# A change to a kernel

A Trainium2 kernel in Tile. Each change is traced through the code before it is run; then its result is given, and at the end why.

## The inputs

From the reference program:

~~~python
D_MODEL = 1024
BATCH = 1
SEQ = 256
DEPTH = 2
HEAD_DIM = 64
A_HEADS = 6
A_WIDTH = A_HEADS * HEAD_DIM
B_Q_HEADS = 6
B_KV_HEADS = 2
B_WIDTH = B_Q_HEADS * HEAD_DIM
B_KV_WIDTH = B_KV_HEADS * HEAD_DIM
C_HEADS = 4
C_WIDTH = C_HEADS * HEAD_DIM
D_MIX = A_WIDTH + B_WIDTH + C_WIDTH
IN_SPLITS = (3 * A_WIDTH, A_WIDTH, 2 * A_HEADS, 2 * A_HEADS,
             B_WIDTH, B_KV_WIDTH, B_KV_WIDTH,
             2 * C_WIDTH, C_WIDTH, C_WIDTH, C_WIDTH)
D_IN = sum(IN_SPLITS)
CONV_K = 5
GDN_CHUNK = 64
HGRN_CHUNK = 64
Q_BLOCK = 128
GRID_W = 64
ROPE_AXIS_DIM = HEAD_DIM // 2
ROPE_THETA = 10000.0
MEM_TOKENS = 256
X_HEADS = 4
X_HEAD_DIM = D_MODEL // X_HEADS
D_FF = 2816
N_EXPERTS = 8
TOP_K = 2
D_FF_EXPERT = 3584
MOE_BLOCK = 128
N_DENSE = (DEPTH + 1) // 2
N_MOE = DEPTH // 2
DN_ALPHA = (2 * DEPTH) ** 0.25
DN_BETA = (8 * DEPTH) ** -0.25
LN_EPS = 1e-5
RMS_EPS = 1e-6
kernel_name = 'hybrid_parallel_heads_deepnorm_encoder'
~~~

The reference program's inputs, by name, type and shape:

~~~text
x: float32 [1, 256, 1024]
mem: float32 [1, 256, 1024]
w_in: float32 [2, 1024, 3480]
conv_w: float32 [2, 5, 1152]
gdn_a_log: float32 [2, 2, 6]
gdn_dt_bias: float32 [2, 2, 6]
gdn_norm_w: float32 [2, 64]
q_norm_w: float32 [2, 64]
k_norm_w: float32 [2, 64]
hgrn_lb_logits: float32 [2, 256]
hgrn_norm_w: float32 [2, 64]
w_out: float32 [2, 1024, 1024]
ln1_g: float32 [2, 1024]
ln1_b: float32 [2, 1024]
xq: float32 [2, 1024, 1024]
xk: float32 [2, 1024, 1024]
xv: float32 [2, 1024, 1024]
xo: float32 [2, 1024, 1024]
ln2_g: float32 [2, 1024]
ln2_b: float32 [2, 1024]
ffn_wg: float32 [1, 1024, 2816]
ffn_wu: float32 [1, 1024, 2816]
ffn_wd: float32 [1, 2816, 1024]
moe_router: float32 [1, 1024, 8]
moe_wg: float32 [1, 8, 1024, 3584]
moe_wu: float32 [1, 8, 1024, 3584]
moe_wd: float32 [1, 8, 3584, 1024]
ln3_g: float32 [2, 1024]
ln3_b: float32 [2, 1024]
~~~

## The kernel

This version passes the check below. Parts that the changes do not touch are left out, as marked.

~~~python
import math
from contextlib import ExitStack, contextmanager
import numpy as np
import concourse.bass as bass
import concourse.tile as tile
from concourse import mybir
from concourse._compat import with_exitstack
F32 = mybir.dt.float32
F32R = mybir.dt.float32r
I32 = mybir.dt.int32
U32 = mybir.dt.uint32
AF = mybir.ActivationFunctionType
OP = mybir.AluOpType
AX = mybir.AxisListType
PSUM = bass.MemoryType.PSUM
P = 128
D = 1024
KT = D // P
S = 256
NH = S // P
L = 2
HD = 64
AH, AW = 6, 384
CH, CW = 4, 256
D_IN = 3480
D_FF = 2816
NE = 8
FE = 3584
XH = 4
ALPHA = (2 * L) ** 0.25
# ... lines 31 to 50 left out
XB = 2
# ... lines 52 to 57 left out
def _constants():
# ... lines 59 to 62 left out
    parts = {}
# ... lines 64 to 70 left out
    parts["iotas"] = np.tile(p[None, :], (P, 1))
    e = np.arange(NE)
    parts["lower"] = np.tile((e[None, :] < e[:, None])[None], (P, 1, 1))
# ... lines 74 to 102 left out
    st = np.stack([-sin, sin], 2).reshape(NH, P, 64).transpose(1, 0, 2)
    parts["cos"], parts["sin"] = ct, st
    for k in ("strict", "incl", "tri", "blk64", "pm", "cos", "sin", "hm", "strict32"):
        parts[k] = parts.pop(k)
    cols, where = [], {}
    at = 0
# ... lines 109 to 114 left out
def _tiles():
# ... lines 116 to 119 left out
    def down(i, n):
        return [(i, k, 2, 0, D) for k in range(0, n // P, 2)]
# ... lines 122 to 140 left out
    for name, tiles in _tiles().items():
        at = 0
# ... lines 143 to 147 left out
def tile_encoder(ctx: ExitStack, tc: tile.TileContext, a: dict, out: bass.AP, cw: dict):
    nc = tc.nc
    V, A, G, T, SY = nc.vector, nc.scalar, nc.gpsimd, nc.tensor, nc.sync
# ... lines 151 to 153 left out
    psa = ctx.enter_context(tc.tile_pool(name="psa", bufs=3, space=PSUM))
    psf = ctx.enter_context(tc.tile_pool(name="psf", bufs=1, space=PSUM))
    psb = ctx.enter_context(tc.tile_pool(name="psb", bufs=4, space=PSUM))
    A.preload_act_table_set("natural_log_exp_and_others")
    def bank(pool, tag, name, dt=F32):
        return pool.tile([P, 512], dt, name=name, tag=tag)
# ... lines 160 to 167 left out
    raws, parts, halves, last_load = [], [], [], []
    in_mixer, layer = [False], [0]
    def rotate(ring):
        ring.append(ring.pop(0))
        return ring[-1]
    @contextmanager
    def weights(name, bufs=2, side="left", ring=parts):
        with tc.tile_pool(name="W" + name, bufs=bufs, side=side, reuse_waits="tile") as pool:
# ... lines 176 to 180 left out
    cmx = cst.enter_context(tc.tile_pool(name="cmx", bufs=1, reuse_waits="tile"))
# ... lines 182 to 192 left out
    before = small("before")
# ... lines 194 to 211 left out
    rows = cmx.tile([P, L, 280], F32, name="rows")
# ... lines 213 to 253 left out
    def in_turn(i):
        e = i.ins.engine
        if e in pinned:
            tc.add_manual_dep(i.ins, pinned[e].ins.name, mybir.DependencyInfo(
                mybir.DependencyClass.NoSync, mybir.DependencyReason.DATA), reason="in_turn")
        pinned[e] = i
    def wload(name, i, k0, n0, c0, n1, late=(), whole=None):
        n = n0 * n1
        W = rotate(parts)
        raw = rotate(raws).tile([P, 2048], F32, name="wr")
        at = where[name, i, k0, n0, c0, n1]
# ... lines 265 to 268 left out
        if not late and gate[0] <= 0 < gate[0] + GATED:
            late = ln_end
# ... lines 271 to 295 left out
        raw = rotate(raws).tile([P, 2048], F32, name="wr")
        at = where[name, i, k0, n0, c0, n1]
# ... lines 298 to 309 left out
        for _ in steps:
# ... lines 311 to 313 left out
        live = list(range(len(parts)))
# ... lines 315 to 363 left out
        for hf in range(NH):
# ... lines 365 to 367 left out
    def rms_rstd(dst, ss, n, bias=None):
        A.activation(dst, ss, AF.Ln, bias=eps_b, scale=1.0 / n)
        A.activation(dst, dst, AF.Exp, scale=-0.5, bias=z_b if bias is None else bias)
# ... lines 371 to 382 left out
        A.activation(dst, src, AF.Exp, scale=-1.0)
        A.activation(dst, dst, AF.Ln, bias=1.0)
    def sigm(dst, src):
        log_sig(dst, src)
        A.activation(dst, dst, AF.Exp, scale=-1.0)
    def mixer(l, xh, xl, kctx):
        wi = ("w_in", l)
        with tc.tile_pool(name=f"mx{l}", bufs=1, reuse_waits="tile") as M, ExitStack() as mctx:
            M1 = mctx.enter_context(tc.tile_pool(name=f"mw{l}", bufs=1, reuse_waits="tile"))
            g2 = slots(M, "g2", 512, 4)
            g_ = slots(M, "a15", AW, A15)
            big = slots(M1, "big", 3 * (S + 4), XB)
# ... lines 395 to 571 left out
            def A2(k_t, v_t, beta, ef, cdp, fb, AT, U64, col_b):
# ... lines 573 to 637 left out
                for hf in range(NH):
                    po = bank(psa, "pa", "ps_o")[:, :AW].rearrange("p (h i) -> p h i", h=AH)
# ... lines 640 to 646 left out
                    first = True
                    for d in range(2):
# ... lines 649 to 651 left out
                        for e in range(2):
# ... lines 653 to 660 left out
                            V.tensor_mul(tq[rr, e::2], pq[rr],
                                         ef[rr, hf, 0, d * 6 + e:d * 6 + 6:2, None].to_broadcast([rr.stop - rr.start, 3, 64]))
                        if len(cs) == 2:
                            V.tensor_add(oa, po if first else oa, tq)
                        else:
                            rest = slice(64 - cs[0] * 64, 128 - cs[0] * 64)
                            if first:
                                V.tensor_copy(oa[rest], po[rest])
                            V.tensor_add(oa[rr], po[rr] if first else oa[rr], tq[rr])
                        first = False
# ... lines 671 to 676 left out
            zs = [g_("zs", (AH, HD)) for _ in range(NH)]
            bd = M.tile([P, NH, 24], F32, name="bd")
            def ev_z(hf, ps):
# ... lines 680 to 682 left out
                G.tensor_mul(zs[hf], zs[hf], rows[:, l, None, 24:88].to_broadcast([P, AH, HD]))
            def heads(f0):
                return proj_feat_steps(*wi, f0 * P, AW, xh, xl, lambda f, ps: ev_conv(f0 + f, ps))
# ... lines 686 to 691 left out
            pb = bank(psb, "pb", "ps_bd")
            for k in range(KT):
                T.matmul(pb[0:24, :S], wh[:, k], xh[:, k], start=k == 0, stop=False)
                T.matmul(pb[0:24, :S], wh[:, k], xl[:, k], start=False, stop=False)
                T.matmul(pb[0:24, :S], wl[:, k], xh[:, k], start=False, stop=k == KT - 1)
            bdT = g2("bdT", (S,))
            A.activation(bdT[0:24], pb[0:24, :S], AF.Copy)
            pb = bank(psb, "pb", "ps_bt")[:, :NH * 24].rearrange("p (h c) -> p h c", h=NH)
            for hf in range(NH):
                T.transpose(pb[:, hf], bdT[0:24, hf * P:hf * P + P], ident[0:24, 0:24])
            A.activation(bd, pb, AF.Copy)
# ... lines 703 to 708 left out
            sg = [c2("sg", (2, CW)) for _ in range(NH)]
            qc = c2("qc", (2, S))
            def ev_q(f, ps):
                sgm = g2("sgm", (S,))
                sigm(sgm, ps)
                V.scalar_tensor_tensor(qc[:, f], sgm, 0.125, ps, op0=OP.mult, op1=OP.mult)
# ... lines 715 to 727 left out
            qk = [M.tile([P, 8, HD], F32, name="qk", bufs=2) for _ in range(NH)]
            wst.close()
            hst = mctx.enter_context(ExitStack())
            halves.append(hst.enter_context(tc.tile_pool(name=f"wh{l}", bufs=2, side="right", reuse_waits="tile")))
            M2 = mctx.enter_context(tc.tile_pool(name=f"my{l}", bufs=1, reuse_waits="tile"))
            oc = [M.tile([P, 3, S], F32, name="oc", tag="kvs", bufs=2).rearrange("p f t -> p (f t)")[:, :CW]
                  .rearrange("p (h d) -> p h d", h=CH) for _ in range(NH)]
            def fill():
                yield from proj_tok_steps(*wi, 3 * AW, AW, xh, xl, ev_z, (qbank, fbank))
                yield from proj_tok_steps(
# ... lines 738 to 740 left out
            run(mixer_c(l, M, big, c2, g2, M2, sg, qc, ci, cg, oc))
            a2 += (A1c(*a1[3:]), col_b)
            raws.remove(KX)
            kx = KX.tile([P, 2048], F32, name="wr").rearrange("p (k t) -> p k t", k=KT)
# ... lines 745 to 752 left out
            ME = (wst if l == L - 1 else kctx).enter_context(
                tc.tile_pool(name=f"me{l}", bufs=1, side="right", reuse_waits="tile"))
# ... lines 755 to 757 left out
            vx = kv.tile([P, NH, D], F32, name="vx")
            def more():
                for i in ks:
                    yield (i - KF) / (1.25 - KF)
                for i in memory_v(l, 0, *mem, vx):
                    yield (1 - KF + i / 4) / (1.25 - KF)
# ... lines 764 to 766 left out
    def memory(parts):
        mr = rotate(raws).tile([P, 2048], F32, name="wr").rearrange("p (k t) -> p k t", k=KT)
        SY.dma_start(mr, a["memT"].rearrange("(k p) t -> p k t", p=P))
        for k0 in (0, 4):
            evac_split(*(t[:, k0:k0 + 4] for t in (*parts, mr)))
        return parts
    def memory_k(l, memh, meml, kx):
        n = 0
        for _ in proj_feat_steps("xk", l, 0, D, memh, meml, lambda f, ps: A.activation(kx[:, f], ps, AF.Copy), fbank):
            n += 1
            yield n / 64
    def memory_v(l, c, memh, meml, vx, banks=None):
        n = 0
        for _ in proj_tok_steps("xv", l, c * 512, 512, memh, meml,
                                lambda hf, ps: A.activation(vx[:, hf, c * 512:c * 512 + 512], ps, AF.Copy), banks):
            n += 1
            yield n / 16
    def head_norm(M, o, nh, gate, tag):
# ... lines 785 to 787 left out
        V.tensor_reduce(ss[:, 0], sq, axis=AX.X, op=OP.add)
        rms_rstd(ss[:, 1], ss[:, 0], HD)
        V.tensor_mul(o, o, ss[:, 1, :, None].to_broadcast([P, nh, HD]))
        V.tensor_mul(o, o, gate)
    def softmax_rows(M, ps, n, scale, pt):
        st = M.tile([P, 3, n], F32, name="sm", bufs=3)
        V.tensor_reduce(st[:, 0], ps, axis=AX.X, op=OP.max)
        V.tensor_scalar(st[:, 0], st[:, 0], -scale, None, op0=OP.mult)
        for i in range(n):
            A.activation(pt[:, i], ps[:, i], AF.Exp, scale=scale, bias=st[:, 0, i:i + 1], accum_out=st[:, 1, i:i + 1])
        V.reciprocal(st[:, 2], st[:, 1])
        for i in range(n):
            V.tensor_scalar(pt[:, i], pt[:, i], st[:, 2, i:i + 1], None, op0=OP.mult)
    def mixer_b(l, M, g_, qk, vb, mh, ml):
        qkT = [M.tile([P, 2, S], F32, name="qkT", bufs=2) for _ in range(2)]
        for hf in range(NH):
# ... lines 804 to 807 left out
            V.tensor_reduce(ss[:, 0], rt, axis=AX.X, op=OP.add)
            rms_rstd(ss[:, 1], ss[:, 0], HD)
            V.tensor_mul(q, q, ss[:, 1, :, None].to_broadcast([P, 8, HD]))
            G.tensor_mul(q[:, 0:6], q[:, 0:6], rows[:, l, None, 88:152].to_broadcast([P, 6, HD]))
            G.tensor_mul(q[:, 6:8], q[:, 6:8], rows[:, l, None, 152:216].to_broadcast([P, 2, HD]))
# ... lines 813 to 815 left out
            for a_ in range(2):
                for b in range(2):
                    V.tensor_mul(sw[:, :, a_, b], qv[:, :, a_, 1 - b], sv[:, a_, b, None, :].to_broadcast([P, 8, 16]))
            G.tensor_mul(q, q, cost[:, hf, None, :].to_broadcast([P, 8, HD]))
# ... lines 820 to 824 left out
            ps = bank(psb, "pb", "ps_qT").rearrange("p (f t) -> p f t", f=4)
# ... lines 826 to 829 left out
        for t in range(3):
            for e in range(2):
# ... lines 832 to 834 left out
                ps = bank(psb, "pb", "ps_sc").rearrange("p (h k) -> p h k", h=2)
                for hf in range(NH):
                    T.matmul(ps[:, hf], qkT[t // 2][r, t % 2, hf * P:hf * P + P], qkT[1][r, 1, :], start=True, stop=True)
                yield (e + 2 * t + 0.33) / 6
                pt = g_("pt", (2, S))
                softmax_rows(M, ps, 2, 0.125, pt)
                pp = bank(psb, "pb", "ps_PT").rearrange("p (k q) -> p k q", k=2)
# ... lines 842 to 845 left out
                yield (e + 2 * t + 0.67) / 6
                po = bank(psb, "pb", "ps_ob")
                oe = slice((h % 2) * 64, (h % 2) * 64 + 64)
                for k in range(2):
                    T.matmul(po[oe, :S], vb[:, k, e, :], PT[:, k, :], start=k == 0, stop=k == 1)
                evac_split(mh[oe, 3 + h // 2, :], ml[oe, 3 + h // 2, :], po[oe, :S])
                yield (e + 2 * t + 1) / 6
    def mixer_c(l, MS, big, c2, g2, M, sg, qc, ci, cg, oc):
# ... lines 854 to 856 left out
        for hf in range(NH):
            sl = g_("sl", (2, CW))
            A.activation(sl, sg[hf], AF.Exp, scale=-1.0)
            if l > 0:
                V.tensor_mul(sl, sl, lb[:, 1, None, :].to_broadcast([P, 2, CW]))
                V.tensor_add(sl, sl, lb[:, 0, None, :].to_broadcast([P, 2, CW]))
                A.activation(sg[hf], sl, AF.Ln)
            sign = 1.0 if l > 0 else -1.0
            kf.append(g_("kf", (2, CW)))
            V.tensor_scalar(kf[hf], sl, -1.0, 1.0, op0=OP.mult, op1=OP.add)
            lfh.append(M.tile([P, 2, CW], F32R, name="lfh", bufs=2))
            lfl.append(M.tile([P, 2, CW], F32R, name="lfl", bufs=2))
            A.activation(lfh[hf], sg[hf], AF.Copy, scale=sign)
            V.scalar_tensor_tensor(lfl[hf], sg[hf], sign, R_(lfh[hf]), op0=OP.mult, op1=OP.subtract)
        kT = [c2("kT", (2, S)) for _ in range(2)]
        for hf in range(NH):
            ps = bank(psb, "pb", "ps_kT").rearrange("p (d h t) -> p d h t", d=2, h=2)
# ... lines 874 to 880 left out
        cd = [M.tile([P, 2, 8], F32, name="cd", bufs=2) for _ in range(2)]
        qd = []
        for hf in range(NH):
            tok = slice(hf * P, hf * P + P)
            ps = bank(psb, "pb", "ps_X").rearrange("p (d h t) -> p d h t", d=2, h=2)
# ... lines 886 to 890 left out
            qd.append(g_("qd", (2, 2, P)))
# ... lines 892 to 897 left out
        kd = [g_("kd", (NH, CW)) for _ in range(2)]
        for d in range(2):
            for hf in range(NH):
                ps = bank(psb, "pb", "ps_kd")[:, :CW]
# ... lines 902 to 905 left out
        yield 0.3
        SA = [[g_("sc", (4, 2, 64)) for _ in range(2)] for _ in range(2)]
        for step in range(7):
            for d in range(2):
# ... lines 910 to 913 left out
                ps = bank(psb, "pb", "ps_B")[:, :P].rearrange("p (h e) -> p h e", h=2)
# ... lines 915 to 921 left out
                else:
                    for hp in range(2):
                        V.scalar_tensor_tensor(sa[m // 4][:, m % 4, hp], sa[n // 4][:, n % 4, hp], cd[d][:, hp, n:n + 1], ps[:, hp],
                                               op0=OP.mult, op1=OP.add)
        pa = M.tile([P, NH, CH, 32], F32, name="pa")
        yield 0.5
        for hf in range(NH):
            tok = slice(hf * P, hf * P + P)
            pss = [bank(psb, "pb", "ps_P")[:, :AW].rearrange("p (l h i) -> p l h i", l=6, h=2) for _ in range(2)]
            for l0, l1 in ((0, 3), (3, 5)):
                X = []
                for d in range(2):
                    X.append(big("X", (3, 2, P)))
                    for hp in range(2):
                        ps = bank(psb, "pb", "ps_X")[:, :(l1 - l0) * P]
# ... lines 937 to 941 left out
                for li in range(l0, l1):
# ... lines 943 to 946 left out
                    for d in range(2):
                        V.tensor_mul(bv(kx)[:, :, :, d], bv(X[d][:, li - l0])[:, :, :, d], bv(kT[d][:, :, tok])[:, :, :, d])
                        G.tensor_mul(bv(qx)[:, :, :, 1 - d], bv(X[d][:, li - l0])[:, :, :, 1 - d],
# ... lines 950 to 956 left out
                    yield 0.5 + 0.4 * (hf * 5 + li + 1) / 10
            for e in range(2):
# ... lines 959 to 964 left out
                V.tensor_mul(mk, pss[e], pm[:, :, None, :].to_broadcast([P, 6, 2, 32]))
                V.tensor_reduce(pa[:, hf, e::2], mk.rearrange("p l h i -> p h i l"), axis=AX.X, op=OP.add)
        for hf in range(NH):
            po = bank(psb, "pb", "ps_oc")[:, :CW].rearrange("p (h e) -> p h e", h=CH)
            for h in range(CH):
                for q in range(4):
                    o = slice(q * 32, q * 32 + 32)
                    T.matmul(po[o, h, :], pa[o, hf, h, :], ci[o, hf, h * 64:h * 64 + 64], start=True, stop=True)
            o = oc[hf]
            A.activation(o, po, AF.Copy)
            for e in range(2):
                r = slice(e * 64, e * 64 + 64)
                pi = bank(psb, "pb", "ps_oi")[:, :P].rearrange("p (h e) -> p h e", h=2)
                for h in range(2):
                    for q in range(4):
                        n = hf * 4 + q
                        ds_ = [d for d in range(2) if n != (0, 7)[d]]
                        for d in ds_:
                            T.matmul(pi[q * 32:q * 32 + 32, h, :], qd[hf][r, d, h, q * 32:q * 32 + 32],
                                     SA[d][n // 4][r, n % 4, h, :], start=d == ds_[0], stop=d == ds_[-1])
                V.tensor_add(o[:, e::2], o[:, e::2], pi)
            gt = cg[:, hf].rearrange("p (h e) -> p h e", h=CH)
            G.tensor_mul(gt, gt, rows[:, l, None, 216:280].to_broadcast([P, CH, HD]))
            head_norm(MS, o, CH, gt, "c")
    def mixed_c(oc, mh, ml):
        for hf in range(NH):
            ps = bank(psb, "pb", "ps_mC")
            for f in range(2):
                T.transpose(ps[:, f * P:(f + 1) * P], oc[hf][:, 2 * f:2 * f + 2].rearrange("p h d -> p (h d)"), ident)
            o = (slice(None), slice(6, 8), slice(hf * P, hf * P + P))
            evac_split(mh[o], ml[o], ps[:, :CW].rearrange("p (f t) -> p f t", f=2))
    def gains(l, i, pool, tag):
# ... lines 997 to 1006 stand in the diff
            G.tensor_add(x, x, lp[:, 1])
    def resid_ln(l, i, pool, srcs, rows_ready=None, parts=None):
        lp = gains(l, i, pool, "lp")
        st = act.tile([P, NH, 2, 6], F32, name="bst", bufs=2)
        mv = act.tile([P, NH, 4], F32, name="mv", bufs=2)
        def add(hf, c, ps):
            xs = x[:, hf, c * 512:c * 512 + 512]
            V.scalar_tensor_tensor(xs, xs, ALPHA, ps, op0=OP.mult, op1=OP.add)
        th, tl = parts() if parts else opT("xT")
        def norm(hf):
            for c in range(2):
                V.bn_stats(st[:, hf, c], x[:, hf, c * 512:c * 512 + 512])
            V.bn_aggr(mv[:, hf, 0:2], st[:, hf])
            A.activation(mv[:, hf, 2:3], mv[:, hf, 1:2], AF.Ln, bias=lne_b)
            A.activation(mv[:, hf, 2:3], mv[:, hf, 2:3], AF.Exp, scale=-0.5, bias=z_b)
            for c in range(2):
                cs = slice(c * 512, c * 512 + 512)
                affine(G if LG & (4 if hf else 1) and c == 1 else V, x[:, hf, cs], mv[:, hf, 0:1], mv[:, hf, 2:3], lp[:, :, cs])
                ps = bank(psb, "pb", "ps_xT").rearrange("p (k t) -> p k t", k=4)
# ... lines 1026 to 1029 left out
        srcs(add, norm)
        gate[0] = FREE0 if i == 0 else FREE
        if rows_ready is not None:
            with tc.issue_after(ln_end[0].ins):
# ... lines 1034 to 1036 left out
    def tok_out(w, xh, xl):
        def srcs(add, norm):
            ws = [[wload(*w, kh * 4, 4, c * 512, 512) for kh in range(2)] for c in range(2)]
            pss = [[bank(psb, "pb", "ps_t") for _ in range(2)] for _ in range(NH)]
            for hf, ks in ((0, range(0, 6)), (1, range(0, HOLD)), (0, range(6, KT)), (1, range(HOLD, KT))):
                ts = slice(hf * P, (hf + 1) * P)
                for c in range(2):
                    ps = pss[hf][c]
                    for k in ks:
                        wh, wl = ws[c][k // 4]
# ... lines 1047 to 1051 left out
                    if ks[-1] == KT - 1:
                        add(hf, c, ps)
# ... lines 1054 to 1056 left out
    def cross(l, mh, ml, kx, vx, rest, ME):
        with (tc.tile_pool(name=f"cx{l}", bufs=1, reuse_waits="tile") as C,
              tc.tile_pool(name=f"lp{l}", bufs=1, reuse_waits="tile") as LP):
            qx = C.tile([P, KT, S], F32, name="qx", tag="qx")
            xh, xl = resid_ln(l, 0, LP, tok_out(("w_out", l), mh, ml), parts=lambda: pair(ME, "xT"))
# ... lines 1062 to 1072 left out
            def values(h, pt):
# ... lines 1074 to 1079 left out
                po = abank("ps_xo").rearrange("p (f q) -> p f q", f=2)
                for f in range(2):
                    fs = slice((2 * h + f) * P, (2 * h + f + 1) * P)
                    for k in range(2):
                        T.matmul(po[:, f], vx[:, k, fs], PT[:, k, :], start=k == 0, stop=k == 1)
                evac_split(oh[:, 2 * h:2 * h + 2], ol[:, 2 * h:2 * h + 2], po)
# ... lines 1086 to 1096 left out
            def ready(hf):
                A.activation(tok[0][:, hf], x[:, hf], AF.Copy)
                G.tensor_sub(tok[1][:, hf], x[:, hf], R_(tok[0][:, hf]))
            return resid_ln(l, 1, LP, tok_out(("xo", l), oh, ol), rows_ready=ready), tok
    def ffn(l, i, xh, xl):
        with tc.tile_pool(name=f"ff{l}", bufs=1, reuse_waits="tile") as FP:
            nch = D_FF // 256
            def srcs(add, norm):
                ys = [[bank(psb, "pb", "ps_y") for _ in range(2)] for _ in range(NH)]
                def down(c, hh, hl):
                    dh, dl = wload("ffn_wd", i, 2 * c, 2, 0, D)
                    for hf in range(NH):
                        ts = slice(hf * P, hf * P + P)
                        for k in range(2):
                            b, e = c == 0 and k == 0, c == nch - 1 and k == 1
                            for n in range(2):
                                ns = slice(n * 512, n * 512 + 512)
                                T.matmul(ys[hf][n], hh[:, k, ts], dh[:, k, ns], start=b, stop=False)
                                T.matmul(ys[hf][n], hh[:, k, ts], dl[:, k, ns], start=False, stop=False)
                                T.matmul(ys[hf][n], hl[:, k, ts], dh[:, k, ns], start=False, stop=e)
                        if c == nch - 1:
                            for n in range(2):
                                add(hf, n, ys[hf][n])
                    if c == nch - 1:
                        for hf in range(NH):
                            norm(hf)
                prev = None
                for c in range(nch):
# ... lines 1125 to 1142 left out
                    if prev:
                        down(*prev)
                    prev = (c, hh, hl)
                down(*prev)
            return resid_ln(l, 2, FP, srcs)
    def moe(l, i, xh, xl, xth, xtl):
        with weights("r3", NX, ring=raws), tc.tile_pool(name="mo", bufs=1, reuse_waits="tile") as O:
            pr = bank(psb, "pb", "ps_rt")
            for hf in range(NH):
                ts = slice(hf * P, hf * P + P)
                for k in range(KT):
                    T.matmul(pr[0:NE, ts], rth[:, k], xh[:, k, ts], start=k == 0, stop=False)
                    T.matmul(pr[0:NE, ts], rth[:, k], xl[:, k, ts], start=False, stop=False)
                    T.matmul(pr[0:NE, ts], rtl[:, k], xh[:, k, ts], start=False, stop=k == KT - 1)
            lgT = O.tile([P, NH, P], F32, name="lgT", tag="pd", bufs=2).rearrange("p h t -> p (h t)")
            V.tensor_copy(lgT[0:NE], pr[0:NE, :S])
            ps = bank(psb, "pb", "ps_r")
            pl = ps[:, :2 * NE].rearrange("p (h e) -> p h e", h=NH)
            for hf in range(NH):
                T.transpose(pl[:, hf], lgT[0:NE, hf * P:hf * P + P], ident[0:NE, 0:NE])
            sm = lambda nm: O.tile([P, NH, NE], F32, name=nm)
            bc = lambda ap: ap[:, :, None].to_broadcast([P, NH, NE])
# ... lines 1165 to 1167 left out
            own = lg[:, :, :, None].to_broadcast([P, NH, NE, NE])
            other = lg[:, :, None, :].to_broadcast([P, NH, NE, NE])
            ge = O.tile([P, 2, 2 * P], F32, name="ge", tag="hs", bufs=HSB)
            gt, eq = (ge[:, j, 0:P].rearrange("p (h e f) -> p h e f", h=NH, e=NE) for j in range(2))
            V.tensor_tensor(gt, other, own, op=OP.is_gt)
            V.tensor_tensor(eq, other, own, op=OP.is_equal)
            V.tensor_mul(eq, eq, lower[:, None].to_broadcast([P, NH, NE, NE]))
            V.tensor_add(eq, eq, gt)
            V.tensor_reduce(rank, eq, axis=AX.X, op=OP.add)
            V.tensor_scalar(sel, rank, 1.5, None, op0=OP.is_lt)
            for j, oh in ((0, oh1), (1, oh2)):
                V.tensor_scalar(oh, rank, float(j), None, op0=OP.is_equal)
                V.tensor_mul(gate, lg, oh)
                V.tensor_reduce(m[:, j], gate, axis=AX.X, op=OP.add)
            V.tensor_sub(m[:, 2], m[:, 1], m[:, 0])
            A.activation(m[:, 3], m[:, 2], AF.Exp)
            V.tensor_scalar(m[:, 4], m[:, 3], 1.0, None, op0=OP.add)
# ... lines 1185 to 1189 left out
            pp = ps[:, 16:16 + 4 * NE].rearrange("p (w h e) -> p w h e", w=2, h=NH)
            T.matmul(pp[:, 0], before, sel, start=True, stop=True)
            T.matmul(pp[:, 1], ones, sel, start=True, stop=True)
            slot = sm("slot")
            V.tensor_scalar(slot, sel, -1000.0, 1000.0, op0=OP.mult, op1=OP.add)
            V.tensor_add(slot, slot, pp[:, 0])
            V.tensor_add(slot[:, 1], slot[:, 1], pp[:, 1, 0])
            cnt = O.tile([P, NE + 1], F32, name="cnt")
            V.tensor_copy(cnt[:, 0:NE], pp[:, 1, 0])
            V.tensor_add(cnt[:, 0:NE], cnt[:, 0:NE], pp[:, 1, 1])
            V.tensor_reduce(cnt[:, NE:NE + 1], cnt[:, 0:NE], axis=AX.X, op=OP.max)
            cnti = O.tile([P, NE + 1], I32, name="cnti")
            V.tensor_copy(cnti, cnt)
            few = O.tile([P, 2, NE], F32, name="few")
            V.tensor_scalar(few[:, 0], cnt[:, 0:NE], HALF + 0.5, None, op0=OP.is_lt)
            V.tensor_scalar(few[:, 1], few[:, 0], -1.0, 1.0, op0=OP.mult, op1=OP.add)
            upper = O.tile([P, P], F32, name="upper")
            V.tensor_scalar(upper, iotas, HALF - 0.5, -float(HALF), op0=OP.is_gt, op1=OP.mult)
            slot2 = sm("slot2")
            V.tensor_scalar(slot2, slot, -float(P), None, op0=OP.add)
            pd_end = []
            def gather(e, sl):
                packs = sl is slot
                keep = lambda *ins: [in_turn(i) for i in ins if packs]
                pd = O.tile([P, NH, P], F32R, name="pd", tag="pd", bufs=2)
                for hf in range(NH):
                    i = V.tensor_scalar(pd[:, hf], iotas, sl[:, hf, e:e + 1], None, op0=OP.is_equal)
                    keep(i)
                pd_end.append(i)
                many = None
                if packs:
                    load = lambda *on: nc.values_load(cnti[0:1, e:e + 1], engines=[i.engine for i in on], min_val=0, max_val=S) > HALF
                    many = load(T), load(A, V)
                g = act.tile([P, 2, KT, P], F32R, name="xg", tag="opTh" if e % 2 == 0 and sl is slot else "opTl")
                gw = O.tile([P, KT, P], F32, name="gw", bufs=2) if packs else None
                at = [None, None]
                def rows_of(n):
                    ns = slice(n * 512, n * 512 + 512)
                    pg = bank(psb, "pb", "ps_gr")
                    for i, src in enumerate((xth, xtl)):
                        for hf in range(NH):
                            keep(T.matmul(pg, pd[:, hf], src[:, hf, ns], start=i + hf == 0, stop=i + hf == NH))
                    rows = O.tile([P, 512], F32, name="rows", tag="fe", bufs=2)
                    keep(A.activation(rows, pg, AF.Copy))
                    at[n] = rows
                def turn_rows(n):
                    pg = bank(psb, "pb", "ps_gt").rearrange("p (k t) -> p k t", k=4)
                    for k in range(4):
                        keep(T.transpose(pg[:, k], at[n][:, k * P:(k + 1) * P], ident))
                    at[n] = pg
                def take(n):
                    ks = slice(4 * n, 4 * n + 4)
                    keep(*evac_split(g[:, 0, ks], g[:, 1, ks], at[n]))
# ... lines 1243 to 1249 stand in the diff
                def products(many, ws, h, l, hw, fold=None):
                    def passes():
                        for j, (out, k, wh, wl, _, b, z) in enumerate(ws):
                            i = T.matmul(out, h[:, k], wh, start=b, stop=False)
                            if j == 0:
                                turn(many, i)
                            T.matmul(out, h[:, k], wl, start=False, stop=False)
                            T.matmul(out, l[:, k], wh, start=False, stop=z)
                    def paired():
                        for j in range(0, len(ws), 2):
                            for f in range(2):
                                out, k, _, _, w, _, _ = ws[j + f]
                                T.matmul(out[f * HALF:f * HALF + HALF], hw[:, k, :HALF], w, start=ws[j][5], stop=ws[j + 1][6],
                                         skip_group_check=True)
                        if fold:
                            fold()
                    if many is None:
                        passes()
                        return
                    with tc.If(many[0]) as c:
# ... lines 1270 to 1272 left out
                def folds(e, pt):
                    fe = O.tile([P, 512], F32, name="fe", tag="fe", bufs=2)
                    in_turn(A.activation(fe, pt, AF.Copy))
                    return lambda: T.matmul(pt[:HALF], fold[e], fe, start=False, stop=True, skip_group_check=True)
                def gates(gs, pt, ws, many, fo):
                    todo = []
                    for kh in range(2):
                        wh, wl, w = ws[kh]
                        for k4 in range(4):
                            k = kh * 4 + k4
                            todo.append((pt, k, wh[:, k4], wl[:, k4], w[:, k4], k == 0, k == KT - 1))
                    products(many, todo, *gs, fo)
                def turned(many, hs):
                    pT = bank(psb, "pb", "ps_hT").rearrange("p (f t) -> p f t", f=4)
                    turn(many, *[T.transpose(pT[:, f], hs[:, f * P:f * P + P], ident) for f in range(4)])
                    hw = None
                    if many is not None:
                        hw = O.tile([P, 4, P], F32, name="hw", bufs=1)
                        turn(many, A.activation(hw, pT, AF.Copy))
                    hh = O.tile([P, 4, P], F32R, name="hh", tag="hh", bufs=2)
# ... lines 1293 to 1306 stand in the diff
                    pg = O.tile([P, NH, P], F32, name="pg", tag="pd", bufs=2)
                    cols = iotas
                    if many is not None:
                        cols = O.tile([P, P], F32, name="cols")
                        keep(V.scalar_tensor_tensor(cols, upper, few[:, 0, e:e + 1], iotas, op0=OP.mult, op1=OP.add))
                    for hf in range(NH):
                        keep(V.tensor_scalar(pg[:, hf], cols, sl[:, hf, e:e + 1], None, op0=OP.is_equal))
                    yield
                    pT = bank(psb, "pb", "ps_pT")
                    for hf in range(NH):
                        keep(T.matmul(pT[:, S:S + 1], pg[:, hf], gate[:, hf, e:e + 1], start=hf == 0, stop=hf == NH - 1))
                    for hf in range(NH):
                        keep(T.transpose(pT[:, hf * P:hf * P + P], pg[:, hf], ident))
                    yield
                    gs = O.tile([P, 1], F32, name="gs", bufs=2)
                    pgT = O.tile([P, S], F32R, name="pgT", tag="pd", bufs=2)
# ... lines 1323 to 1347 stand in the diff
                    fold[e] = O.tile([P, HALF], F32, name="fold", bufs=2)
                    V.tensor_scalar(fold[e], ident[:, HALF:], few[:, 0, e:e + 1], None, op0=OP.mult)
                steps = [(e, c) for e in experts for c in range(NC)]
                order, made = [], {}
                for n, step in enumerate(steps):
                    order += [(*step, "g", 0), (*step, "g", 1), (*step, "u", 0), (*step, "u", 1)]
                    if n:
                        order += [(*steps[n - 1], "d", 0), (*steps[n - 1], "d", 1)]
                order += [(*steps[-1], "d", 0), (*steps[-1], "d", 1)]
                def split(n=1):
                    for _ in range(n):
                        if not order:
                            return
                        e, c, w, j = key = order.pop(0)
                        cond = () if counts[e] is None else counts[e][1:]
                        held = [ln_end[0], pd_end[0]] if late and (e, c) == steps[0] else ()
                        if w == "d":
# ... lines 1365 to 1379 stand in the diff
                for f, n in zip((0, 0, 1, 2, 1, 2), (0, 1, 0, 0, 1, 1)):
                    nxt[2][f](n)
                counts[experts[0]] = nxt[1]
                split(4)
                prev = comb = None
                for e, c in steps:
                    if c == 0:
                        gs, many, _ = nxt
# ... lines 1388 to 1397 stand in the diff
                        if h == 0:
                            f = experts[experts.index(e) + 1]
                            nxt = gather(f, sl)
                            counts[f] = nxt[1]
                        job = nxt[2]
                    gates(gs, ptg, ws[0], many, None)
                    if c == 1 and comb:
                        run(comb)
                        comb = None
                    go(last)
# ... lines 1408 to 1418 stand in the diff
                    split()
                    if many is not None:
                        fo[0] = folds(e, ptu)
                    go(last)
                    if fo[0] and c == 0:
                        fo[0]()
# ... lines 1425 to 1431 stand in the diff
                    split()
                    turn(many, V.tensor_mul(hs, hs, ptu))
                    if c == 0:
# ... lines 1435 to 1479 stand in the diff
        for k0 in (0, 4):
            ks = slice(k0, k0 + 4)
            SY.dma_start(xt[:, ks], a["xT"].rearrange("(k p) t -> p k t", p=P)[:, ks])
            evac_split(xh[:, ks], xl[:, ks], xt[:, ks])
    KX = ctx.enter_context(tc.tile_pool(name="kx", bufs=1, side="right", reuse_waits="tile"))
    raws.append(KX)
    wst = ctx.enter_context(ExitStack())
    wst.enter_context(weights("a", side="right"))
    for l in range(L):
        kctx = ctx.enter_context(ExitStack())
        pieces[0] = PM
        in_mixer[0], layer[0] = True, l
        mh, ml, kx, vx, rest, ME = mixer(l, xh, xl, kctx)
        pieces[0] = PC
        in_mixer[0] = False
        last = l == L - 1
        if last:
            cst.close()
        more = ctx.enter_context(ExitStack())
        more.enter_context(weights(f"r{l}", NRAW - 2 if last else RB, ring=raws))
        more.enter_context(weights(f"c{l}", WL if last else WB))
        x2 = cross(l, mh, ml, kx, vx, rest, ME)
        kctx.close()
        raws.append(KX)
# ... lines 1504 to 1509 left out
        if not last:
            more.close()
def layout(inputs):
    f = {k: np.asarray(v) for k, v in inputs.items()}
    c, where = _constants()
    rows = np.concatenate([f["gdn_a_log"].reshape(L, 12), f["gdn_dt_bias"].reshape(L, 12), f["gdn_norm_w"],
                           f["q_norm_w"], f["k_norm_w"], f["hgrn_norm_w"]], 1)
    arrays = {
        "consts": c, "rows": rows, "lbl": f["hgrn_lb_logits"],
# ... lines 1519 to 1521 left out
        "lnp": np.stack([f[k] for k in ("ln1_g", "ln1_b", "ln2_g", "ln2_b", "ln3_g", "ln3_b")], 1),
    }
    for k, tiles in _tiles().items():
# ... lines 1525 to 1527 left out
def kernel(**inputs):
# ... lines 1529 to 1536 left out
    out = nc.dram_tensor("out_0_dram", (S, D), F32, kind="ExternalOutput").ap()
# ... lines 1538 to 1540 left out
    return r.results[0]["out_0_dram"].reshape(1, S, D)
~~~

## The check

Each version is built for the chip and then run in the instruction-level simulator with its race detector on. The run must end, and the outputs must be finite and agree with the reference within bounds. A version can fail by a data race, a semaphore race, a deadlock, NaN or inf, wrong values, a read of memory that it has not written, or a refusal by the build. The simulator fills memory that was never written with NaN and refuses most reads of bytes that still belong to an earlier tile. Tile gives a tile its slot at its first write; tiles of one tag take their slots in the order in which the code first writes them, while other ready work may be reordered; a deadlock over slots is found when the kernel is built.

## Change 1, to the kernel above

~~~diff
--- before.py
+++ after.py
@@ -997,10 +997,11 @@
         lp = pool.tile([P, 2, D], F32, name=tag)
         A.dma_start(lp, a["lnp"][l, 2 * i:2 * i + 2][None].to_broadcast([P, 2, D]))
         return lp
-    def affine(e, x, mean, rstd, lp):
+    def affine(e, x, mean, rstd, lp, to=None):
         if e is V:
-            V.scalar_tensor_tensor(x, x, mean, lp[:, 0], op0=OP.subtract, op1=OP.mult)
-            V.scalar_tensor_tensor(x, x, rstd, lp[:, 1], op0=OP.mult, op1=OP.add)
+            to = x if to is None else to
+            V.scalar_tensor_tensor(to, x, mean, lp[:, 0], op0=OP.subtract, op1=OP.mult)
+            V.scalar_tensor_tensor(to, to, rstd, lp[:, 1], op0=OP.mult, op1=OP.add)
         else:
             G.tensor_scalar(x, x, mean, rstd, op0=OP.subtract, op1=OP.mult)
             G.tensor_mul(x, x, lp[:, 0])
@@ -1243,7 +1244,7 @@
                     if packs:
                         keep(A.activation(gw[:, ks], at[n], AF.Copy))
                 return (g[:, 0], g[:, 1], gw), many, (rows_of, turn_rows, take)
-            def expert_run(experts, sl, late=False):
+            def expert_run(experts, sl, late=False, summed=None):
                 NC = FE // 512
                 pend = []
                 turn = lambda many, *ins: [in_turn(i) for i in ins if many is not None]
@@ -1293,14 +1294,14 @@
                     hl = O.tile([P, 4, P], F32R, name="hl", tag="hl", bufs=2)
                     turn(many, *evac_split(hh, hl, pT))
                     return hh, hl, hw
-                def down(many, c, f0, hs, ye, ws, fo):
-                    dh, dl, w = ws
+                def down(many, c, cols, rows, hs, ye, ws, fo):
                     todo = []
-                    for n in range(2):
-                        for f in range(2):
-                            b, z = c == 0 and f0 + f == 0, c == NC - 1 and f0 + f == 3
+                    for n in cols:
+                        for f in rows:
+                            dh, dl, w = ws[f // 2]
+                            b, z = c == 0 and f == 0, c == NC - 1 and f == 3
                             ns = slice(n * 512, n * 512 + 512)
-                            todo.append((ye[n], f0 + f, dh[:, f, ns], dl[:, f, ns], w[:, f, ns], b, z))
+                            todo.append((ye[n], f, dh[:, f % 2, ns], dl[:, f % 2, ns], w[:, f % 2, ns], b, z))
                     products(many, todo, *hs, fo)
                 def combine(e, many, ye, first):
                     keep = lambda *ins: turn(many, *ins)
@@ -1323,25 +1324,37 @@
                     keep(A.activation(gs, pT[:, S:S + 1], AF.Copy))
                     keep(A.activation(pgT, pT[:, :S], AF.Copy))
                     yield
-                    ys = []
-                    for n in range(2):
+                    final = e == experts[-1]
+                    def take(n):
                         yh = O.tile([P, 512], F32R, name="yh", tag="hh", bufs=2)
                         yl = O.tile([P, 512], F32R, name="yl", tag="hl", bufs=2)
                         keep(A.activation(yh, ye[n], AF.Copy, scale=gs))
                         keep(V.scalar_tensor_tensor(yl, ye[n], gs, R_(yh), op0=OP.mult, op1=OP.subtract))
-                        ys.append((yh, yl))
+                        return yh, yl
+                    def give(n, yh, yl):
+                        pos = [bank(psb, "pb", "ps_co") for _ in range(NH)]
+                        for part, last in ((yh, False), (yl, True)):
+                            for hf in range(NH):
+                                keep(T.matmul(pos[hf], pgT[:, hf * P:hf * P + P], part, start=not last, stop=last))
+                        for hf in range(NH):
+                            xs = x[:, hf, n * 512:n * 512 + 512]
+                            if first:
+                                keep(V.scalar_tensor_tensor(xs, xs, ALPHA, pos[hf], op0=OP.mult, op1=OP.add))
+                            else:
+                                keep(V.tensor_add(xs, xs, pos[hf]))
+                            if final and summed:
+                                summed(hf, n)
+                    if final:
+                        for n in range(2):
+                            y = take(n)
+                            yield
+                            give(n, *y)
+                        yield
+                        return
+                    ys = [take(n) for n in range(2)]
                     yield
                     for n in range(2):
-                        yh, yl = ys[n]
-                        for hf in range(NH):
-                            po = bank(psb, "pb", "ps_co")
-                            keep(T.matmul(po, pgT[:, hf * P:hf * P + P], yh, start=True, stop=False))
-                            keep(T.matmul(po, pgT[:, hf * P:hf * P + P], yl, start=False, stop=True))
-                            xs = x[:, hf, n * 512:n * 512 + 512]
-                            if first:
-                                keep(V.scalar_tensor_tensor(xs, xs, ALPHA, po, op0=OP.mult, op1=OP.add))
-                            else:
-                                keep(V.tensor_add(xs, xs, po))
+                        give(n, *ys[n])
                     yield
                 fold, counts = {}, {}
                 def folding(e):
@@ -1365,15 +1378,21 @@
                             made[key] = wload("moe_wd", i * NE + e, 4 * c + 2 * j, 2, 0, D, (), cond)
                         else:
                             made[key] = wload("moe_w" + w, i * NE + e, j * 4, 4, c * 512, 512, held, cond)
-                def down_steps(many, e, c, hs, ye, fo):
+                def down_steps(many, e, c, hs, ye, fo, early=False, by_cols=False):
                     split()
                     parts = turned(many, hs)
                     split()
                     yield
                     if c == 0:
                         ye[:] = [bank(psb, "pb", "ps_ye") for _ in range(2)]
+                    ws = [made.pop((e, c, "d", j)) for j in range(2)]
+                    if by_cols:
+                        for n in range(2):
+                            down(many, c, (n,), range(4), parts, ye, ws, None)
+                            yield
+                        return
                     for j in range(2):
-                        down(many, c, 2 * j, parts, ye, made.pop((e, c, "d", j)), fo() if j else None)
+                        down(many, c, range(2), (2 * j, 2 * j + 1), parts, ye, ws, fo() if early == (j == 0) else None)
                     yield
                 go = lambda gen: next(gen) if gen else None
                 nxt = gather(experts[0], sl)
@@ -1388,10 +1407,11 @@
                         if many is not None:
                             folding(e)
                         ye = []
+                    final = (e, c) == steps[-1]
                     ptg, ptu = abank("ps_gu"), abank("ps_gu")
                     ws = [[made.pop((e, c, w, j)) for j in range(2)] for w in "gu"]
                     fo = [None]
-                    last = down_steps(*prev, lambda: fo[0] if c else None) if prev else None
+                    last = down_steps(*prev, lambda: fo[0] if c else None, final) if prev else None
                     h = c - NC + 4
                     job = None
                     if h in (0, 1) and e != experts[-1]:
@@ -1408,11 +1428,14 @@
                     if prev and c == 0:
                         comb = combine(prev[1], prev[0], prev[4], late and prev[1] == experts[0])
                         go(comb)
+                    if final:
+                        comb = combine(e, many, ye, late and e == experts[0])
+                        go(comb)
                     if job:
                         job[0](h)
                     fg = folds(e, ptg) if many is not None else None
                     gates(gs, ptu, ws[1], many, fg)
-                    if c == 0:
+                    if c == 0 or final:
                         go(comb)
                     if job:
                         job[1](h)
@@ -1425,7 +1448,7 @@
                     hs = O.tile([P, 512], F32, name="hs", tag="hs", bufs=HSB)
                     turn(many, A.activation(hs, ptg, AF.Silu))
                     split()
-                    if c == 0:
+                    if c == 0 or final:
                         go(comb)
                     if job:
                         job[2](h)
@@ -1435,45 +1458,47 @@
                         go(comb)
                     split()
                     prev = many, e, c, hs, ye
-                comb = combine(prev[1], prev[0], prev[4], late and prev[1] == experts[0])
-                last = down_steps(*prev, lambda: None)
-                for gen in last, comb, comb, comb, last, comb, comb:
+                last = down_steps(*prev, None, by_cols=True)
+                for gen in last, last, comb, last, comb, comb:
                     go(gen)
-            expert_run(range(NE), slot, late=True)
-            lp = act.tile([P, 2, D], F32, name="lp", tag="opTh")
-            with tc.issue_after(last_load[0].ins):
-                SY.dma_start(lp, a["lnp"][l, 4:6][None].to_broadcast([P, 2, D]))
-            big = nc.values_load(cnti[0:1, NE:NE + 1], min_val=0, max_val=S)
             st = act.tile([P, NH, 2, 6], F32, name="bst", bufs=2)
             mv = act.tile([P, NH, 4], F32, name="mv", bufs=2)
             shift = O.tile([P, 1], F32, name="shift")
-            def stats():
-                for n in range(2):
-                    for hf in range(NH):
-                        V.bn_stats(st[:, hf, n], x[:, hf, n * 512:n * 512 + 512])
+            def stats(hf, n):
+                return V.bn_stats(st[:, hf, n], x[:, hf, n * 512:n * 512 + 512])
+            def finish():
+                normed = rotate(raws).tile([P, 2048], F32, name="wr").rearrange("p (h d) -> p h d", h=NH)
                 for hf in range(NH):
                     V.bn_aggr(mv[:, hf, 0:2], st[:, hf])
                 A.activation(mv[:, :, 2], mv[:, :, 1], AF.Sqrt, bias=lne_b)
                 V.reciprocal(mv[:, :, 3], mv[:, :, 2])
                 V.scalar_tensor_tensor(shift, mv[:, 0, 0:1], -1.0, mv[:, 0, 3:4], op0=OP.mult, op1=OP.mult)
-            stats()
+                for hf in range(NH):
+                    for n in range(2):
+                        ns = slice(n * 512, n * 512 + 512)
+                        xs, to = x[:, hf, ns], normed[:, hf, ns]
+                        if hf == 0 and n == 1:
+                            A.activation(to, xs, AF.Identity, bias=shift, scale=mv[:, hf, 3:4])
+                            G.tensor_mul(to, to, lp[:, 0, ns])
+                            G.tensor_add(to, to, lp[:, 1, ns])
+                        else:
+                            affine(V, xs, mv[:, hf, 0:1], mv[:, hf, 3:4], lp[:, :, ns], to)
+                        SY.dma_start(out[hf * P:(hf + 1) * P, n * 512:n * 512 + 512], to)
+            expert_run(range(NE), slot, late=True, summed=lambda hf, n: in_turn(stats(hf, n)))
+            lp = act.tile([P, 2, D], F32, name="lp", tag="opTh")
+            with tc.issue_after(last_load[0].ins):
+                SY.dma_start(lp, a["lnp"][l, 4:6][None].to_broadcast([P, 2, D]))
+            finish()
+            big = nc.values_load(cnti[0:1, NE:NE + 1], min_val=0, max_val=S)
             with tc.If(big > P):
                 for e in range(NE):
                     ce = nc.values_load(cnti[0:1, e:e + 1], min_val=0, max_val=S)
                     with tc.If(ce > P):
                         expert_run([e], slot2)
-                stats()
-            for hf in range(NH):
-                for n in range(2):
-                    ns = slice(n * 512, n * 512 + 512)
-                    xs = x[:, hf, ns]
-                    if hf == 0 and n == 1:
-                        A.activation(xs, xs, AF.Identity, bias=shift, scale=mv[:, hf, 3:4])
-                        G.tensor_mul(xs, xs, lp[:, 0, ns])
-                        G.tensor_add(xs, xs, lp[:, 1, ns])
-                    else:
-                        affine(V, xs, mv[:, hf, 0:1], mv[:, hf, 3:4], lp[:, :, ns])
-                    SY.dma_start(out[hf * P:(hf + 1) * P, n * 512:n * 512 + 512], xs)
+                for hf in range(NH):
+                    for n in range(2):
+                        stats(hf, n)
+                finish()
     xh, xl = opT("x0")
     with tc.tile_pool(name="xin", bufs=1) as xin:
         xt = xin.tile([P, KT, S], F32, name="xt")
~~~

### Trace

1. The diff, hunk by hunk.
- `affine`: optional `to` for the VectorE branch.
- `expert_run`: new argument `summed`.
- `down`: takes `cols`, `rows` and both weight parts `ws`; indexes `ws[f // 2]`, `f % 2`; PSUM `ye[n]`.
- `combine`: split into `take` (tags "hh", "hl", bufs 2) and `give` (two "pb" banks together); a separate order for the last expert.
- `down_steps`: pops both "d" weights at once; `early`, `by_cols`.
- Main loop: `final`; the last expert's `combine` is created inside the last trip and advanced three times there (tags "pd", "pb", `cols`, `gs`).
- Tail: `last, last, comb, last, comb, comb`.
- `stats(hf, n)`, `finish()` with `normed` from `raws`; `out` is written before `tc.If(big > P)` and again inside it.

2. `affine`. `resid_ln` passes no `to`, so `to = x` and both instructions are unchanged. In `finish` both `to` and `x` are SBUF fp32 `[P, 512]` slices starting at partition 0, which VectorE accepts.

3. `down` without `by_cols`. j=0: n 0,1 with f 0,1 from `ws[0]`; j=1: f 2,3 from `ws[1]` at `f % 2` = 0,1. This is the old `f0 + f` list. `paired` takes entries in twos: (n, 0), (n, 1), the same bank, `start=ws[j][5]` true only at c=0, f=0. With `by_cols`, c=6: per n the pairs are (0,1), (2,3), and `z` falls on f=3. Each bank gets four k-tiles in order. `fo=None` is passed directly, never called. Are both "d" keys in `made` at the earlier pop? The old code popped j=0 and j=1 in the same generator segment, and `products` calls no `split`; both exist at that point.

4. `early == (j == 0)`. With `early` False the test is true for j=1, the old placement. With `final` True it is true for j=0, so the `ptu` fold moves to the first call. `fo[0] = folds(e, ptu)` stands before that `go(last)`, so `fe` is written and the fold matmul reads it inside `paired`. At the final trip c=6, so the lambda returns `fo[0]`. The fold is issued once, before `V.tensor_mul(hs, hs, ptu)`. In `expert_run([e], slot2)` `fo[0]` is None.

5. Yields of `combine`: Y1 after `pg`, Y2 after `pT` is written, Y3 after `gs` and `pgT`. Final trip: created and `go` (Y1), `go` after the up gates (Y2), `go` after Silu (Y3). The fourth `go(comb)` stays under `if c == 0:`. Is an earlier `comb` overwritten unfinished? `if c == 1 and comb: run(comb); comb = None` clears it at c=1, and the final trip is c=6. Tail: `last` (turned), `last` (pop, columns 0, yield), `comb` (`take(0)`, yield), `last` (columns 1, yield), `comb` (`give(0)`, `take(1)`, yield), `comb` (`give(1)`, yield). No `next` runs past a last yield. `take(0)` reads `ye[0]` after its stop matmul, `take(1)` reads `ye[1]` after its own. `ye` is the list filled by `ye[:] =`, shared by reference.

6. Tags "hh"/"hl", two slots each. In the tail `turned` writes `hh` (slot A; the c=5 tile is released by the down in the final trip). `take(0)` writes `yh0` into slot B. `take(1)` needs a third: `hh` is freed by the columns-1 matmuls, `yh0` by `give(0)`; both stand before `take(1)` in the code. Could the pinned order invert this? ScalarE order is `yh0`, `yh1`; TensorE order is turn of columns 0, turn of columns 1, `give(0)`, `give(1)`; VectorE is `yl0`, adds and stats of n=0, `yl1`. Every wait points back in code order, so no cycle forms.

7. Banks "pb", four slots. Final trip: `ye[0]`, `ye[1]` live; `ps_hT` of c=5 is evacuated in the first `go(last)`; `ps_pT` is third, evacuated at Y3. Tail: `ps_hT` third again. `give(0)`: `ye[0]` released by `take(0)`, `ye[1]` live, `pos[0]`, `pos[1]`: three. `give(1)`: `pos` of n=0 are released by their adds. Non-final experts: both `take`s release the old `ye`; the next expert's `ye` pair is written at c=1. If `give` runs at c=0 it holds two banks plus at most gather or `ps_hT` banks; `job` runs at h=0,1, that is c=3,4 (`h = c - 7 + 4`), not at c=0 or 1. At most two `ye` plus two `pos`: four, the limit. The two accumulation groups interleave but sit in separate tiles, hence separate banks, so `start=not last` on `pos[1]` does not clear the bits of `pos[0]`; the Trainium skill's PSUM — Partial Sum Buffer page confines that clear to the output's bank.

8. Tag "pd", two slots. At c=6 of the last expert no gather follows, and its `pd` was consumed long before. `pg` and `pgT` take the two slots, `pgT` held until `give(1)`. `few`, `upper`, `slot`, `gate` are written before `expert_run`. `gs` has bufs 2.

9. `summed`. `st` is now declared before `expert_run`, and `stats(hf, n)` follows the last expert's add into that slice, for all four (hf, n). In `expert_run(range(NE), slot)` `final` is true only for expert 7; `first` only for expert 0. `finish` reads `st[:, hf]` after all four writes. `lp` is looked up when `finish()` is called, after its assignment and DMA. Its slot "opTh" is shared with `xg` of even experts; expert 6's gates end before expert 7 begins. `last_load[0]` is set in lines left out.

10. `normed`. One more `rotate(raws)` after the last weight load. The slot frees once the `wr` tile that held it has its readers done; `w` from `wload` may be such a tile, read by `paired` in the tail, all before `finish` in the code. All 2×1024 columns are written before each DMA reads its slice; the (0,1) slice goes ScalarE, GpSimd, GpSimd, all in SBUF. `x` is left un-normalised, so the extra experts inside the If add onto the correct sum. No pool grows: the shape equals the other `wr` tiles.

11. Second write to `out`. If `big > P`, the four DMAs inside the If write the same DRAM as the four before it. The Trainium skill's DMA: Bandwidth & Descriptors page says two DMAs on one queue are not ordered, so the order depends on a tracked write-after-write wait. Tile records dependencies from access history; whether it covers this external tensor is not printed. The mean load is 256×2/8 = 64 tokens per expert, so a count above 128 is unlikely, and the branch most likely does not execute. Inside it, the `wload`s rotate onto the pool holding the first `normed`, whose readers are DMAs issued before the If; the second `normed` is written and read wholly within the block.

12. Weighing. No printed line gives a certain fault. Slot counts reach their limits (four "pb", two "hh") without exceeding them. The riskiest new access is `take(0)` reading `ye[0]` on ScalarE and VectorE while TensorE accumulates `ye[1]`; `ye[:] = [bank(psb, "pb", "ps_ye") for _ in range(2)]` makes them separate banks, and the stop at f=3 precedes the read. Residual risks are a build-time cycle from the pinned order around the `tc.If` blocks and the double write of `out` in a branch unlikely to run. The version is forecast to pass.

Verdict before the run: it passes the check (chance of passing: 77 in 100).

### Result

The version passed the check. It also gave the right result on a Trainium2 chip.

## Why change 1 passed

A near version deadlocked:

~~~text
DeadlockException: Deadlock detected!
Tile wr_20552 (needed by I-20519, BassTileConditionalBlock from kernel.py::1494) is waiting for a slot of tag 'wr' (without tag= or offset=, a tile's tag is its name) of pool 'Wr1' (bufs=5); only 1 of that tag's slots is held (by wr_20471), but this control-flow block can't start until as many are free as its body uses.
If the tiles on a line above must be live at the same time, raise bufs= for their tag or give some of them another tag.
  line 1561, in kernel: with tile.TileContext(nc, schedule_with_timeline_sim=True) as tc:
~~~

From that version to this one:

~~~diff
--- before.py
+++ after.py
@@ -1347,6 +1347,8 @@
                     if final:
                         for n in range(2):
-                            give(n, *take(n))
+                            y = take(n)
                             yield
+                            give(n, *y)
+                        yield
                         return
                     ys = [take(n) for n in range(2)]
@@ -1458,5 +1460,5 @@
                     prev = many, e, c, hs, ye
                 last = down_steps(*prev, None, by_cols=True)
-                for gen in last, last, comb, last, comb:
+                for gen in last, last, comb, last, comb, comb:
                     go(gen)
             st = act.tile([P, NH, 2, 6], F32, name="bst", bufs=2)
@@ -1466,4 +1468,5 @@
                 return V.bn_stats(st[:, hf, n], x[:, hf, n * 512:n * 512 + 512])
             def finish():
+                normed = rotate(raws).tile([P, 2048], F32, name="wr").rearrange("p (h d) -> p h d", h=NH)
                 for hf in range(NH):
                     V.bn_aggr(mv[:, hf, 0:2], st[:, hf])
@@ -1486,5 +1489,4 @@
             with tc.issue_after(last_load[0].ins):
                 SY.dma_start(lp, a["lnp"][l, 4:6][None].to_broadcast([P, 2, D]))
-            normed = rotate(raws).tile([P, 2048], F32, name="wr").rearrange("p (h d) -> p h d", h=NH)
             finish()
             big = nc.values_load(cnti[0:1, NE:NE + 1], min_val=0, max_val=S)
~~~

The weak place is `normed`, a new "wr" tile from `rotate(raws)`, beside `tc.If(big > P)`, whose body also takes "wr" tiles through `wload`. Here `normed = rotate(raws).tile([P, 2048], F32, name="wr")` stands inside `finish()`, so each call has its own tile. The first has its four `SY.dma_start` reads before the If, and its slot comes free. The second is written and read inside the block.

The near version allocates `normed` once, outside `finish()`. The second `finish()`, inside the If, uses that same tile, so its slot stays held when the block must start. The message states the deciding rule: a control-flow block "can't start until as many are free as its body uses". It names pool 'Wr1', bufs=5, with one slot held by wr_20471, and wr_20552, needed by the block I-20519, waiting for a slot. `normed` is the only "wr" tile in the printed lines that is used both before and after the start of that block, so wr_20471 is `normed`. The message places the block at line 1494, which by the line numbers of the second diff is `with tc.If(ce > P):`, inside `tc.If(big > P)`. Four free slots are not enough, so the body needs all five. The other lines that differ reorder `take` and `give` and touch no "wr" tile. The rule comes from the message. The build raises this whether or not the branch would execute. In the kernel before change 1 no "wr" tile was used both before and inside the If in the printed lines: the final normalisation was done in place on `x`, after the If.

Whether either run took the branch is not shown; its second write to `out` counts as not run.

The trace in hindsight. The forecast was right. Step 11 held the deciding fact: the first `normed` has its readers "before the If" and the second lives "wholly within the block". It did not state the block's slot rule, and step 12 ranked `take(0)` as riskier. Step 7 left open where `give` runs for the earlier experts, though printed lines decide it: the `go(comb)` calls reach only the `take` yield at c=0, and `if c == 1 and comb:` with `run(comb)` runs `give` at c=1, before the new `ye` pair is taken, with at most four banks. Steps 9 and 10 rested on left-out lines (`last_load`, `wload`). The result settles the doubt about a build-time cycle and the slot counts. The double write of `out` stays open: the mean of 64 tokens per expert is right, but that no count exceeds 128 was a guess.

To carry over. When a change takes a new tile from a tag that a `tc.If` body also uses, check that the tile's last use comes before the block, that it is allocated inside it, or that enough of the tag's slots are still free for the block to start. A tile used on both sides holds a slot that the block may need in order to start.
